# A change to a kernel

A Trainium2 kernel in Tile for eight cores. Each change is traced through the code before it is run; then its result is given, and at the end why.

## The inputs

From the reference program:

~~~python
D_MODEL = 1024
BATCH = 1
SEQ = 1024
DEPTH = 1
GRID_W = 64
HEAD_DIM = 64
NA_HEADS = 4
NA_ROWS_MAX = 8
NA_COLS = 16
SWA_Q_HEADS = 8
SWA_KV_HEADS = 2
SWA_WINDOW = 128
SWA_BLOCK = 128
POOL_WINDOWS = (2, 4, 8, 16)
POOL_GROUP_DIM = 64
D_A = NA_HEADS * HEAD_DIM
D_B = SWA_Q_HEADS * HEAD_DIM
D_BKV = SWA_KV_HEADS * HEAD_DIM
D_C = len(POOL_WINDOWS) * POOL_GROUP_DIM
D_MIX = D_A + D_B + D_C
D_IN = 3 * D_A + D_B + 2 * D_BKV + D_C
N_GROUPS = 4
EXPERTS_PER_GROUP = 8
N_EXPERTS = N_GROUPS * EXPERTS_PER_GROUP
TOP_K_INNER = 2
D_EXPERT = 256
RMS_EPS = 1e-6
kernel_name = 'hybrid_natten_swa_pool_hmoe_encoder'
_drawn_inputs = setup_float32
def setup_float32(seed: int = 0) -> dict:
    key = jax.random.key(0)
    ks = jax.random.split(key, 17)
    n = jax.random.normal
    f32 = jnp.float32
    return {
        'x': n(ks[0], (BATCH, SEQ, D_MODEL), f32),
        'norm1_g': 1.0 + 0.05 * n(ks[1], (DEPTH, D_MODEL), f32),
        'w_in': n(ks[2], (DEPTH, D_MODEL, D_IN), f32) * D_MODEL ** -0.5,
        'nat_bias': 0.2 * n(ks[3], (DEPTH, NA_HEADS, 2 * NA_ROWS_MAX - 1, 2 * NA_COLS - 1), f32),
        'swa_sink': n(ks[4], (DEPTH, SWA_Q_HEADS), f32),
        'pool_w': n(ks[5], (DEPTH, len(POOL_WINDOWS), POOL_GROUP_DIM, POOL_GROUP_DIM), f32) * POOL_GROUP_DIM ** -0.5,
        'pool_scale': 1.0 + 0.1 * n(ks[6], (DEPTH, D_C), f32),
        'w_out': n(ks[7], (DEPTH, D_MIX, D_MODEL), f32) * D_MIX ** -0.5,
        'norm2_g': 1.0 + 0.05 * n(ks[8], (DEPTH, D_MODEL), f32),
        'router_g_w': n(ks[9], (DEPTH, D_MODEL, N_GROUPS), f32) * D_MODEL ** -0.5,
        'router_g_b': 0.01 * n(ks[10], (DEPTH, N_GROUPS), f32),
        'router_e_w': n(ks[11], (DEPTH, D_MODEL, N_EXPERTS), f32) * D_MODEL ** -0.5,
        'router_e_b': 0.01 * n(ks[12], (DEPTH, N_EXPERTS), f32),
        'expert_w_gate': n(ks[13], (DEPTH, N_EXPERTS, D_MODEL, D_EXPERT), f32) * D_MODEL ** -0.5,
        'expert_w_up': n(ks[14], (DEPTH, N_EXPERTS, D_MODEL, D_EXPERT), f32) * D_MODEL ** -0.5,
        'expert_w_down': n(ks[15], (DEPTH, N_EXPERTS, D_EXPERT, D_MODEL), f32) * D_EXPERT ** -0.5,
        'final_g': 1.0 + 0.05 * n(ks[16], (D_MODEL,), f32),
    }
def setup_float32(seed=0):
    import zlib
    import numpy as np
    out = dict(_drawn_inputs(seed))
    spreads = {}
    factors = {'swa_sink': 2.83, 'router_g_b': 3.567, 'router_e_b': 5.039}
    for name, (base, spread) in spreads.items():
        noise = np.random.default_rng([zlib.crc32(name.encode()), seed]).standard_normal(out[name].shape)
        drawn = base * np.exp(spread * noise) if base else spread * noise
        out[name] = __import__('jax').numpy.asarray(drawn.astype(out[name].dtype))
    for name, factor in factors.items():
        out[name] = (out[name] * factor).astype(out[name].dtype)
    return out
def setup_inputs():
    return {k: jnp.asarray(v).astype(jnp.bfloat16) for k, v in setup_float32(0).items()}
~~~

## The kernel

This version passes the check below. Parts that the changes do not touch are left out, as marked.

~~~python
import contextlib
import numpy as np
import concourse.bass as bass
from concourse import mybir
from concourse.libnrt import PhysicalAddress, get_dma_mask_from_physical, logical_to_physical_core_id
F32 = mybir.dt.float32
BF = mybir.dt.bfloat16
U32 = mybir.dt.uint32
ALU = mybir.AluOpType
ACT = mybir.ActivationFunctionType
AX = mybir.AxisListType
NEG = -1.0e30
C = 22
H2 = C // 2
PIECES = 4
G8 = [list(range(8))]
def input_shard_spec():
    return {}
def _bf16(a):
    import ml_dtypes
    return np.ascontiguousarray(a.astype(ml_dtypes.bfloat16))
def _tables():
    absd = np.full((8, 128, 384), 1.0e30, np.float32)
    nam = np.full((8, 2, 64, 74), NEG, np.float32)
    pa = np.zeros((8, 128, 4, 128), np.float32)
    pe = np.zeros((8, 128, 4, 128), np.float32)
    cs = np.clip(np.arange(64) - 8, 0, 48)
    for c in range(8):
# ... lines 29 to 41 left out
        for g, w in enumerate((2, 4, 8, 16)):
            for t in range(128):
                T = c * 128 + t
# ... lines 45 to 54 left out
def kernel(tc, ins, outs):
    nc = tc.nc
    V, S, P, T, Y = nc.vector, nc.scalar, nc.gpsimd, nc.tensor, nc.sync
# ... lines 58 to 61 left out
    pa_d = nc.inline_tensor(_bf16(np.concatenate([pa_h, pe_h], axis=2)), name="pa")
# ... lines 63 to 65 left out
    cst = np.concatenate([eye, np.tile(np.arange(1, C + 1, dtype=np.float32), (128, 1)), np.tile(np.arange(8, dtype=np.float32), (128, 1))], axis=1)
    cst_d = nc.inline_tensor(np.ascontiguousarray(cst), name="cst")
    scr = nc.dram_tensor("biasrows", [4, 21, 64], BF)
# ... lines 69 to 74 left out
    ):
        def pA(shape, dt=F32, name="pA"):
            return ps.tile(shape, dt, name=name, tag="A", bufs=4)
        def pT(shape, dt=F32, name="pT"):
            return ps.tile(shape, dt, name=name, tag="T", bufs=2)
        def pO(shape, dt=F32, name="pO"):
            return ps.tile(shape, dt, name=name, tag="O", bufs=2)
        def sb(shape, dt, name, tag=None):
            return cp.tile(shape, dt, name=name, tag=tag or name)
        def wload(q, t, c0, n, lo=0, hi=8):
            return q.dma_start(
                out=t[:, lo:hi], in_=w_in[128 * lo : 128 * hi, c0 : c0 + n].rearrange("(c p) n -> p c n", p=128)
            )
        def after(dma, earlier, kind=mybir.DependencyClass.Sync):
            tc.add_manual_dep(dma.ins, earlier.ins.name, mybir.DependencyInfo(kind, mybir.DependencyReason.DATA))
        with tc.manual_schedule():
            def awake(n, tile):
                for i in range(n):
                    T.matmul(tile, lhsT=zero[:, 0:128], rhs=zero[:, 0 : tile.shape[-1]], start=True, stop=True)
# ... lines 94 to 98 left out
            oT = sb([128, 8, 128], BF, "oT")
            P.memset(kna[:].rearrange("p a b -> p (a b)").bitcast(F32), 0.0)
            exchange = contextlib.ExitStack()
            with tc.sbuf_pool(name="none", bufs=1):
                cc = exchange.enter_context(tc.collective(replica_groups=G8, shared_outs=[ksw[:], kna[:], ue_all[:]], sems=3))
                NOSYNC = mybir.DependencyClass.NoSync
# ... lines 105 to 137 left out
                nhalf = sb([128, 1], F32, "nhalf")
# ... lines 139 to 159 left out
                V.tensor_copy(out=g1f[:], in_=gtp1[:])
                def rstd_of(ss, name):
                    m = sb([128, 1], F32, name + "m")
                    if ss.shape[-1] == 1:
                        P.tensor_scalar(out=m[:], in0=ss[:], scalar1=1e-6, scalar2=None, op0=ALU.add)
                    elif ss.shape[-1] == 2:
                        P.tensor_scalar(out=m[:], in0=ss[:, 0:1], scalar1=ss[:, 1:2], scalar2=1e-6, op0=ALU.add, op1=ALU.add)
                    else:
                        P.tensor_scalar(out=ss[:, 3:4], in0=ss[:, 0:1], scalar1=ss[:, 1:2], scalar2=1e-6, op0=ALU.add, op1=ALU.add)
                        P.tensor_tensor(out=m[:], in0=ss[:, 2:3], in1=ss[:, 3:4], op=ALU.add)
                    r = sb([128, 1], F32, name)
                    P.tensor_tensor(out=r[:], in0=m[:], in1=nhalf[:], op=ALU.pow)
                    return r
# ... lines 173 to 200 left out
                def neighbours(window, own, first, needs, sem):
                    for arm in tc.SwitchCoreId([mybir.EngineType.Pool], n=128):
# ... lines 203 to 205 left out
                        for r in sorted(range(8), key=lambda r: abs(r - rank)):
# ... lines 207 to 211 left out
                            if r in needs(rank):
                                total += bin(get_dma_mask_from_physical(phys[r], phys[rank])).count("1")
                        cc.wait_inc(sem, total, acquire=[window[:]])
                def first_s(r):
                    return min(max(r - 1, 0), 5)
                def first_n(r):
                    return min(max(r - 2, 0), 3)
                def needs_s(r):
                    return range(first_s(r), first_s(r) + 3)
                def needs_n(r):
                    top = [min(max(row - 4, 0), 8) for row in (2 * r, 2 * r + 1)]
                    return range(top[0] // 2, (top[1] + 7) // 2 + 1)
# ... lines 224 to 236 left out
                def swa_bias(heads):
                    for h in heads:
                        if h < 4:
                            V.tensor_scalar(out=bias_s[:, h], in0=absd[:], scalar1=-(2.0 ** -(h + 1)), scalar2=None, op0=ALU.mult)
                        else:
                            S.mul(bias_s[:, h], absd[:], -(2.0 ** -(h + 1)))
                sinkf = sb([128, 8], F32, "sinkf")
                def swa_q(kvh):
                    qp = pA([128, 2, 128], name="qp")
                    for m in range(2):
                        for k in range(8):
                            T.matmul(qp[:, m], lhsT=wqb[:, kvh, k, 128 * m : 128 * m + 128], rhs=hT[:, k], start=k == 0, stop=k == 7)
                    for half in range(2):
                        o = qs[64 * kvh : 64 * kvh + 64, 4 * kvh : 4 * kvh + 4].rearrange("p (m t) f -> p t m f", t=2)[:, half]
                        V.scalar_tensor_tensor(out=o, in0=qp[64 * half : 64 * half + 64], scalar=0.125, in1=rb[64 * half : 64 * half + 64].unsqueeze(1).broadcast_to([64, 2, 128]), op0=ALU.mult, op1=ALU.mult)
                evac = []
                def natten_k():
                    kpa = pO([128, 2, 128], name="kpa")
                    for m in range(2):
                        for k in range(8):
                            T.matmul(kpa[:, m], lhsT=wkva[:, 0, k, 128 * m : 128 * m + 128], rhs=hT[:, k], start=k == 0, stop=k == 7)
                    return kpa
                def natten_v():
                    vpa = pO([128, 256], name="vpa")
                    for k in range(8):
                        T.matmul(vpa[:], lhsT=hT[:, k], rhs=wkva[:, 1, k], start=k == 0, stop=k == 7)
                    return vpa
                def natten_send(vpa):
                    evac.append(S.activation(out=kva[:, 256:512], in_=vpa[:], func=ACT.Copy, scale=rs1[:]))
                    wload(Y, wqa, 0, 256)
                def natten_exchange():
                    V.tensor_copy(out=kna[:, bass.ds((vpid >= 1) + (vpid >= 2) + (vpid >= 6) + (vpid >= 7), 1)], in_=kva[:].unsqueeze(1))
                    neighbours(kna, kva, first_n, needs_n, cc.sems[1])
                    d0 = 9 - ((pid >= 1) + (pid >= 2) + (pid >= 6) + (pid >= 7)) * 2
                    for i in range(2):
                        base = scr[0, bass.ds(d0 - i, 12), :]
                        src = bass.AP(base.tensor, base.offset + 33, [[1, 64], [21 * 64, 4], [1, 640]])
                        third = Y.dma_start(out=btr[64 * i : 64 * i + 64], in_=src)
                        for e in evac:
                            after(third, e)
                    for e in evac:
                        after(third, e)
                def natten_q():
                    qpa = pA([128, 2, 128], name="qpa")
                    for m in range(2):
                        for k in range(8):
                            T.matmul(qpa[:, m], lhsT=wqa[:, k, 128 * m : 128 * m + 128], rhs=hT[:, k], start=k == 0, stop=k == 7)
                    for half in range(2):
                        r = slice(64 * half, 64 * half + 64)
                        o = qn[r].rearrange("p (m t) f -> p t m f", t=2)[:, half]
                        V.scalar_tensor_tensor(out=o, in0=qpa[r], scalar=0.125, in1=rb[r].unsqueeze(1).broadcast_to([64, 2, 128]), op0=ALU.mult, op1=ALU.mult)
# ... lines 288 to 290 left out
                def late(out_, in_):
                    later.append(Y.dma_start(out=out_, in_=in_))
# ... lines 293 to 304 left out
                def w_out_load(hh):
                    late(wo[:, 2 * hh : 2 * hh + 2], w_out[256 * hh : 256 * hh + 256].rearrange("(c p) n -> p c n", p=128))
                def loads():
# ... lines 308 to 325 left out
                    for e in range(4):
                        late(wg[e][:], eg[bass.ds(pid + 8 * e, 1)].rearrange("o (c p) n -> p (o c) n", p=128))
                        late(wu[e][:], eu[bass.ds(pid + 8 * e, 1)].rearrange("o (c p) n -> p (o c) n", p=128))
                        late(wd[e][:], ed[bass.ds(pid + 8 * e, 1)].rearrange("o (c p) n -> p (o c) n", p=128))
                        if e < 2:
                            big.extend(later[-3:])
                    late(gf[:], bass.AP(ins["final_g"][:].tensor, 0, [[0, 128], [1, 1024]]))
                    for i in range(2, len(big)):
                        after(big[i], big[i - 2])
                    return later[-7]
                uo = sb([128, 256], BF, "uo")
                ue = sb([16, 256], BF, "ue")
# ... lines 338 to 340 left out
                def pool_u():
                    up = pO([128, 256], name="up")
                    for k in range(8):
                        T.matmul(up[:], lhsT=hT[:, k], rhs=wcu[:, k], start=k == 0, stop=k == 7)
                    S.activation(out=uo[:], in_=up[:], func=ACT.Copy, scale=rs1[:])
                def pool_edges():
                    uep = pO([16, 256], name="uep")
                    T.matmul(uep[:], lhsT=tri[:, 128:144], rhs=uo[:], start=True, stop=True)
                    ue_ready = S.copy(out=ue[:], in_=uep[:])
                    after(fourth[0], ue_ready)
                    inc = cc.remote_dma_broadcast_einops(ue_all[:], ue[:], remote_sem=cc.sems[2], repeat="R p f -> S (R p) f")
                    cc.wait_inc(cc.sems[2], inc, acquire=[ue_all[:]])
                pool = {}
                def pool_d():
                    dp = pA([64, 4, 128], name="dp")
                    for g in range(4):
                        gs = slice(64 * g, 64 * g + 64)
                        T.matmul(dp[:, g], lhsT=uo[:, gs], rhs=pa[:, g], start=True, stop=False)
                        T.matmul(dp[:, g, 0:8], lhsT=ue_all[:, gs], rhs=pet[:, g, 0:8], start=False, stop=False)
                        T.matmul(dp[:, g, 120:128], lhsT=ue_all[:, gs], rhs=pet[:, g, 8:16], start=False, stop=True)
                    pool["dp"] = dp
                def pool_out():
                    ocp = pA([128, 2, 128], name="ocp")
                    for g in range(4):
                        T.matmul(ocp[64 * (g % 2) : 64 * (g % 2) + 64, g // 2], lhsT=pw[:, g], rhs=dT[:, g], start=True, stop=True)
                    V.tensor_tensor(out=oT[:, 6:8], in0=ocp[:], in1=pscf.unsqueeze(2).broadcast_to([128, 2, 128]), op=ALU.mult)
                nm = sb([128, 16], F32, "nm")
                den = sb([128, 12], F32, "den")
                rden = sb([128, 12], F32, "rden")
                es = sb([128, 8], F32, "es")
                osb = sb([128, 768], BF, "osb")
                probs, outp = {}, {}
                def scores_s(pair):
                    pr = wk.tile([128, 768], BF, name="pr", tag="pr", bufs=4)
                    probs[pair] = pr
                    sps = []
                    for i in range(2):
                        sp = pA([128, 384], name="sp")
                        T.matmul(sp[:], lhsT=qs[:, 2 * pair + i], rhs=ksw[:, :, 0:128], start=True, stop=True)
                        sps.append(sp)
                    for i in range(2):
                        h = 2 * pair + i
                        sneg = wk.tile([128, 640], F32, name="sneg", tag="sneg", bufs=3)
                        m = nm[:, 4 + h : 5 + h]
                        V.tensor_tensor_reduce(out=sneg[:, 0:384], in0=sps[i][:], in1=bias_s[:, h], scale=-1.0, scalar=nsink[:, h : h + 1], op0=ALU.add, op1=ALU.min, accum_out=m)
                        S.activation(out=pr[:, 384 * i : 384 * i + 384], in_=sneg[:, 0:384], func=ACT.Exp, scale=-1.0, bias=m, accum_out=den[:, 4 + h : 5 + h])
                scn = {}
                def scores_n(h):
                    kc = 128 * (h // 2)
                    spa = pA([128, 384], name="spa")
                    spb = pA([128, 256], name="spb")
                    for sp, lo, n in ((spa, 0, 3), (spb, 3, 2)):
                        T.matmul(sp[:], lhsT=idb[:], rhs=btr[:, h, 128 * lo : 128 * (lo + n)].rearrange("p (a b) -> p a b", b=64)[:, :, ::-1], start=True, stop=False)
                        T.matmul(sp[:], lhsT=qn[:, h], rhs=kna[:, lo : lo + n, kc : kc + 128], start=False, stop=True)
                    sneg = wk.tile([128, 640], F32, name="sneg", tag="sneg", bufs=3)
                    scn[h] = spa, spb, sneg
                def softmax_n(h, part):
                    spa, spb, sneg = scn[h]
                    if part == 0:
                        V.tensor_tensor_reduce(out=sneg[:, 0:384], in0=spa[:], in1=namf[:, 0:384], scale=-1.0, scalar=3.0e38, op0=ALU.add, op1=ALU.min, accum_out=nm[:, 12 + h : 13 + h])
                    else:
                        V.tensor_tensor_reduce(out=sneg[:, 384:640], in0=spb[:], in1=namf[:, 384:640], scale=-1.0, scalar=nm[:, 12 + h : 13 + h], op0=ALU.add, op1=ALU.min, accum_out=nm[:, h : h + 1])
                        pr = wk.tile([128, 768], BF, name="pr", tag="pr", bufs=4)
                        probs[4 + h] = pr
                        S.activation(out=pr[:, 0:640], in_=sneg[:], func=ACT.Exp, scale=-1.0, bias=nm[:, h : h + 1], accum_out=den[:, h : h + 1])
                def turned(pair):
                    ptp = pT([128, 6, 128], BF, "ptp")
                    for b in range(6 if pair < 4 else 5):
                        T.transpose(ptp[:, b], probs[pair][:, 128 * b : 128 * b + 128], idb[:])
                    return ptp
                def evacuated(ptp, nblk, on_act):
                    pt = wk.tile([128, 6, 128], BF, name="pt", tag="pt", bufs=2)
                    if on_act:
                        S.copy(out=pt[:, 0:nblk], in_=ptp[:, 0:nblk])
                    else:
                        V.tensor_copy(out=pt[:, 0:nblk], in_=ptp[:, 0:nblk])
                    return pt
                def values_s(pair, pt):
                    for i in range(2):
                        h = 2 * pair + i
                        for b in range(3):
                            T.matmul(outp["s"][:, h], lhsT=pt[:, 3 * i + b], rhs=ksw[:, b, 128 + 64 * (h // 4) : 192 + 64 * (h // 4)], start=b == 0, stop=b == 2)
                def values_n(h, pt):
                    if h == 0:
                        outp["n"] = pO([128, 4, 64], name="op_n")
                    for b in range(5):
                        T.matmul(outp["n"][:, h], lhsT=pt[:, b], rhs=kna[:, b, 256 + 64 * h : 320 + 64 * h], start=b == 0, stop=b == 4)
                def normalized(o, lo, n):
                    V.tensor_tensor(out=osb[:, 64 * lo : 64 * (lo + n)].rearrange("p (a b) -> p a b", b=64), in0=o[:], in1=rden[:, lo : lo + n].unsqueeze(2).broadcast_to([128, n, 64]), op=ALU.mult)
                def transposed_out(lo, n):
                    otp = pA([128, 4, 128], BF, "otp")
                    for m in range(n // 2):
                        T.transpose(otp[:, m], osb[:, 64 * lo + 128 * m : 64 * lo + 128 * m + 128], idb[:])
                    V.tensor_copy(out=oT[:, lo // 2 : (lo + n) // 2], in_=otp[:, 0 : n // 2])
                dl = {}
                def project(n, ks):
                    lo, hi = parts[n]
                    if n not in dl:
                        dl[n] = pA([128, hi - lo], name="dl")
                    for k in ks:
                        k = k % 8
                        T.matmul(dl[n][:], lhsT=oT[:, k], rhs=wo[:, k, lo:hi], start=k == 2, stop=k == 7)
                parts = ((0, 512), (512, 768), (768, 1024))
                swa_bias(range(4))
                swa_q(0)
                kpa = natten_k()
                evac.append(V.tensor_tensor(out=kva[:, 0:256].rearrange("p (a b) -> p a b", a=2), in0=kpa[:], in1=rb[:].unsqueeze(1).broadcast_to([128, 2, 128]), op=ALU.mult))
                swa_bias(range(4, 8))
                V.tensor_copy(out=sinkf[:], in_=sink[:])
                scores_s(0)
                vpa = natten_v()
# ... lines 452 to 455 left out
                t0 = turned(0)
                p0 = evacuated(t0, 6, False)
                swa_q(1)
                t1 = turned(1)
                p1 = evacuated(t1, 6, True)
                outp["s"] = pO([128, 8, 64], name="op_s")
                awake(2, outp["s"][:].rearrange("p a b -> p (a b)"))
                scores_s(2)
                natten_q()
                scores_s(3)
                values_s(0, p0)
                values_s(1, p1)
                scores_n(0)
                t2 = turned(2)
                scores_n(1)
                softmax_n(0, 0)
                softmax_n(0, 1)
                p2 = evacuated(t2, 6, True)
                t3 = turned(3)
                softmax_n(1, 0)
                softmax_n(1, 1)
                scores_n(2)
                p3 = evacuated(t3, 6, False)
                pool_u()
                V.tensor_tensor(out=es[:], in0=nm[:, 4:12], in1=sinkf[:], op=ALU.add)
                S.activation(out=es[:], in_=es[:], func=ACT.Exp)
                softmax_n(2, 0)
                softmax_n(2, 1)
                scores_n(3)
                values_s(2, p2)
                t0 = turned(4)
                values_s(3, p3)
                pool_edges()
                exchange.close()
                t1 = turned(5)
                softmax_n(3, 0)
                softmax_n(3, 1)
                V.tensor_tensor(out=den[:, 4:12], in0=den[:, 4:12], in1=es[:], op=ALU.add)
                V.reciprocal(out=rden[:, 4:12], in_=den[:, 4:12])
                normalized(outp["s"], 4, 8)
                fill = pA([128, 512], name="fill")
                awake(2, fill[:])
                ts = pA([128, 4, 128], BF, "otp")
                for m in range(4):
                    T.transpose(ts[:, m], osb[:, 256 + 128 * m : 384 + 128 * m], idb[:])
                p0 = evacuated(t0, 5, False)
                S.copy(out=oT[:, 2:6], in_=ts[:])
                p1 = evacuated(t1, 5, False)
                values_n(0, p0)
                t2 = turned(6)
                p2 = evacuated(t2, 5, True)
                values_n(1, p1)
                t3 = turned(7)
                p3 = evacuated(t3, 5, False)
                dl[0] = pO([128, 512], name="dl")
                project(0, (2, 3))
                values_n(2, p2)
                project(0, (4,))
                values_n(3, p3)
                V.reciprocal(out=rden[:, 0:4], in_=den[:, 0:4])
                normalized(outp["n"], 0, 4)
                project(0, (5,))
                gtp = pA([128, 18], BF, "gtp")
                T.transpose(gtp[:], grow[:], idb[0:18, 0:18])
                S.copy(out=gcol[:], in_=gtp[:])
                pool_d()
                S.copy(out=dT[:], in_=pool["dp"][:])
                project(1, (2, 3, 4))
                transposed_out(0, 4)
                project(1, (5,))
                project(2, (2, 3))
                pool_out()
                project(2, (4, 5))
                project(0, (0, 1))
                project(1, (0, 1))
                project(2, (0, 1))
                project(0, (6, 7))
                project(1, (6, 7))
                project(2, (6, 7))
            xr_all = sb([128, 4, 2, 8, 4, C], BF, "xr_all", "wkva")
            xg_v = sb([128, 4, 8, 4, C], BF, "xg_v", "kva_all")
            xg_s = sb([128, 4, 8, 4, C], BF, "xg_s", "bias_s")
            cc = exchange.enter_context(tc.collective(replica_groups=G8, shared_outs=[xr_all[:]], sems=4))
            wrf = sb([128, 8, 36], F32, "wrf")
            whl = sb([128, 8, 72], BF, "whl")
            P.tensor_tensor(out=wrf[:], in0=wr[:], in1=g2f.unsqueeze(2).broadcast_to([128, 8, 36]), op=ALU.mult)
            P.tensor_copy(out=whl[:, :, 0:36], in_=wrf[:])
            P.tensor_tensor(out=whl[:, :, 36:72], in0=wrf[:], in1=whl[:, :, 0:36], op=ALU.subtract)
            x2 = sb([128, 1024], F32, "x2")
            dlb = sb([128, 1024], BF, "dlb")
            ss2 = sb([128, 4], F32, "ss2")
            dTt = sb([128, 8, 128], BF, "dTt")
            lgp = pA([128, 36], name="lgp")
            def logits(ks, rows, ends):
                for k in ks:
                    for j in range(2):
                        T.matmul(lgp[:], lhsT=rows[:, k], rhs=whl[:, k, 36 * j : 36 * j + 36], start=(rows is xTr and j == 0 and k == 0), stop=(ends and j == 1 and k == 7))
            dtps = {}
            def added(n):
                lo, hi = parts[n]
                V.tensor_tensor(out=x2[:, lo:hi], in0=dl[n][:], in1=xo[:, lo:hi], op=ALU.add)
            def rounded(n, on_act):
                lo, hi = parts[n]
                if on_act:
                    S.copy(out=dlb[:, lo:hi], in_=dl[n][:])
                else:
                    V.tensor_copy(out=dlb[:, lo:hi], in_=dl[n][:])
            def squared(n):
                lo, hi = parts[n]
                S.activation(out=junk[:, lo:hi], in_=x2[:, lo:hi], func=ACT.Square, scale=1.0 / 32.0, accum_out=ss2[:, n : n + 1])
            def turned_dl(ks):
                dtps[ks] = pT([128, 4, 128], BF, "dtp")
                for i, k in enumerate(ks):
                    T.transpose(dtps[ks][:, i], dlb[:, 128 * k : 128 * k + 128], idb[:])
            first, rest = tuple(range(4)), tuple(range(4, 8))
            logits(range(8), xTr, False)
            rounded(0, True)
            added(1)
            turned_dl(first)
            added(0)
            rounded(1, True)
            rounded(2, True)
            turned_dl(rest)
            V.tensor_copy(out=dTt[:, 0:4], in_=dtps[first][:])
            logits(first, dTt, False)
            squared(1)
            squared(0)
            added(2)
            V.tensor_copy(out=dTt[:, 4:8], in_=dtps[rest][:])
            squared(2)
            logits(rest, dTt, True)
            rs2 = rstd_of(ss2, "rs2")
            h2 = sb([128, 1024], BF, "h2")
            S.activation(out=h2[:], in_=x2[:], func=ACT.Copy, scale=rs2[:])
            lg = sb([128, 36], F32, "lg")
            V.scalar_tensor_tensor(out=l8[:, 0:4], in0=lgp[:, 0:4], scalar=rs2[:], in1=rb_[:, 0:4], op0=ALU.mult, op1=ALU.add)
            V.scalar_tensor_tensor(out=lg[:, 4:36], in0=lgp[:, 4:36], scalar=rs2[:], in1=rb_[:, 4:36], op0=ALU.mult, op1=ALU.add)
            gm = sb([128, 8], F32, "gm")
            V.max(out=gm[:], in_=l8[:])
            pen = sb([128, 4], F32, "pen")
            V.tensor_scalar(out=pen[:], in0=l8[:, 0:4], scalar1=gm[:, 0:1], scalar2=NEG, op0=ALU.is_lt, op1=ALU.mult)
            lm = sb([128, 32], F32, "lm")
            V.tensor_tensor(out=lm[:].rearrange("p (a b) -> p a b", a=4), in0=lg[:, 4:36].rearrange("p (a b) -> p a b", a=4), in1=pen[:].unsqueeze(2).broadcast_to([128, 4, 8]), op=ALU.add)
            em = sb([128, 8], F32, "em")
            V.max(out=em[:], in_=lm[:])
            Mb = sb([128, 32], BF, "Mb")
            V.tensor_scalar(out=Mb[:], in0=lm[:], scalar1=em[:, 1:2], scalar2=None, op0=ALU.is_ge)
            idle = pO([128, 512], name="idle")
            awake(6, idle[:])
            posp = pA([128, 32], name="posp")
            T.matmul(posp[:], lhsT=tri[:, 0:128], rhs=Mb[:], start=True, stop=True)
            novp = pA([1, 32], name="novp")
            T.matmul(novp[:], lhsT=onesb[:], rhs=Mb[:], start=True, stop=True)
            awake(2, idle[:])
            pos = sb([128, 32], F32, "pos")
            V.tensor_tensor(out=pos[:], in0=posp[:], in1=Mb[:], op=ALU.mult)
            ngm = sb([128, 1], F32, "ngm")
            S.mul(ngm[:], gm[:, 0:1], -1.0)
# ... lines 614 to 616 left out
            gsum = sb([128, 1], F32, "gsum")
            S.activation(out=gex[:], in_=l8[:, 0:4], func=ACT.Exp, bias=ngm[:], accum_out=gsum[:])
            eex = sb([128, 32], F32, "eex")
            S.activation(out=eex[:], in_=lm[:], func=ACT.Exp, bias=nem[:])
            D = sb([128, 32, C], BF, "D")
            def onehot(j):
                V.tensor_tensor(
                    out=D[:, 8 * j : 8 * j + 8], in0=pos[:, 8 * j : 8 * j + 8].unsqueeze(2).broadcast_to([128, 8, C]),
                    in1=iotaC.unsqueeze(1).broadcast_to([128, 8, C]), op=ALU.is_equal,
                )
            onehot(0)
            onehot(1)
            M = 8 * H2
# ... lines 630 to 633 left out
            def gate_up(j):
                gps = pA([128, 2, 2, 8, H2], name="gps")[:]
                ups = pA([128, 2, 2, 8, H2], name="ups")[:]
                for ps_, w in ((gps, wg[j]), (ups, wu[j])):
                    for m in range(2):
                        for k in range(8):
                            T.matmul(ps_[:, m], lhsT=w[:, k, 128 * m : 128 * m + 128], rhs=xr_all[:, j, k // 4, :, k % 4].rearrange("p s (h a) -> p h s a", h=2), start=k == 0, stop=k == 7)
                gu[j] = gps, ups
            def activated(j):
                gps, ups = gu[j]
                sg = wk.tile([128, 2, 2, 8, H2], F32, name="sg", tag="sneg", bufs=3)
                S.activation(out=sg[:], in_=gps, func=ACT.Silu)
                hx[j] = wk.tile([128, 2, 2, 8, H2], BF, name="hx", tag="hx")
                fl = "p m h s c -> p (m h s c)"
                V.tensor_tensor(out=hx[j][:].rearrange(fl), in0=sg[:].rearrange(fl), in1=ups.rearrange(fl), op=ALU.mult)
            last = None
            incs = []
            for j in range(4):
                if j == 3:
                    cc.wait_inc(cc.sems[0], incs[0], acquire=[xr_all[:, 0]])
                    gate_up(0)
                for i in range(8):
                    k = i // 2 + 4 * (i % 2)
                    gp = (pA, pT, pA, pO)[i % 4]([128, 8, C], name="gp")
                    T.matmul(gp[:], lhsT=h2[:, 128 * k : 128 * k + 128], rhs=D[:, 8 * j : 8 * j + 8], start=True, stop=True)
                    if i % 2:
                        last = S.activation(out=xg_s[:, j, :, k - 4], in_=gp[:], func=ACT.Copy, scale=g2f[:, k : k + 1])
                    else:
                        V.tensor_scalar(out=xg_v[:, j, :, k], in0=gp[:], scalar1=g2f[:, k : k + 1], scalar2=None, op0=ALU.mult)
                incs.append(sum(cc.remote_dma_broadcast_einops(
                    xr_all[:, j, h].rearrange("p s k c -> p s (k c)"), xg[:, j].rearrange("p s k c -> p s (k c)"),
                    remote_sem=cc.sems[j], rearrange="R p S f -> S p R f",
                ) for h, xg in enumerate((xg_v, xg_s))))
                if j < 2:
                    onehot(j + 2)
# ... lines 669 to 671 left out
            for j in range(1, 4):
                cc.wait_inc(cc.sems[j], incs[j], acquire=[xr_all[:, j]])
            exchange.close()
            after(held, last)
            ew = sb([128, 32], F32, "ew")
            esum = sb([128, 1], F32, "esum")
            V.tensor_tensor_reduce(out=ew[:], in0=eex[:], in1=Mb[:], scale=1.0, scalar=0.0, op0=ALU.mult, op1=ALU.add, accum_out=esum[:])
            wden = sb([128, 1], F32, "wden")
            V.tensor_tensor(out=wden[:], in0=esum[:], in1=gsum[:], op=ALU.mult)
            V.reciprocal(out=wden[:], in_=wden[:])
            W32 = sb([128, 32], F32, "W32")
            V.tensor_scalar(out=W32[:], in0=ew[:], scalar1=wden[:], scalar2=None, op0=ALU.mult)
            DW = sb([128, 4, 2, 8, H2], BF, "DW")
            for j in range(4):
                V.tensor_tensor(
                    out=DW[:, j].rearrange("p h s a -> p s h a"), in0=D[:, 8 * j : 8 * j + 8].rearrange("p s (h a) -> p s h a", h=2),
                    in1=W32[:, 8 * j : 8 * j + 8].unsqueeze(2).unsqueeze(3).broadcast_to([128, 8, 2, H2]),
                    op=ALU.mult,
                )
            gate_up(1)
            activated(0)
            WT = sb([8 * H2, 8, 128], BF, "WT")
            wtp = pT([8 * H2, 8, 128], BF, "wtp")
            for j in range(4):
                for hh in range(2):
# ... lines 697 to 701 left out
            P.tensor_tensor(out=x2h[:, 1], in0=x2[:], in1=x2h[:, 0], op=ALU.subtract)
            fin = sb([128, 8, 1024], BF, "fin", "wo")
            P.memset(fin[:, 1:8].rearrange("p a b -> p (a b)").bitcast(F32), 0.0)
            with tc.collective(replica_groups=G8, shared_outs=[y[:] for y in yr], sems=4) as cc:
                def down(j):
                    for hh in range(2):
                        for n in range(2):
                            yp = (pT, pO)[n]([M, 512], name="yp")
                            for m in range(2):
                                T.matmul(yp[:], lhsT=hx[j][:, m, hh], rhs=wd[j][:, m, 512 * n : 512 * n + 512], start=m == 0, stop=m == 1)
                            if n == 0:
                                V.tensor_copy(out=ys[j][:, hh, 0:512], in_=yp[:])
                            else:
                                S.copy(out=ys[j][:, hh, 512:1024], in_=yp[:])
                    return cc.remote_dma_broadcast_einops(yr[j][:], ys[j][:], remote_sem=cc.sems[j], rearrange="R (S a) h f -> S (R a) h f")
                incs = []
                for j in range(4):
                    incs.append(down(j))
                    if j < 2:
                        gate_up(j + 2)
                        activated(j + 2)
                for j in range(4):
                    cc.wait_inc(cc.sems[j], incs[j], acquire=[yr[j][:]])
            halves = ((0, 512), (512, 1024))
            mo = [pA([128, hi - lo], name="mo") for lo, hi in halves]
            for n, (lo, hi) in enumerate(halves):
                for i in range(2):
                    T.matmul(mo[n][:], lhsT=idb[:], rhs=x2h[:, i, lo:hi], start=i == 0, stop=False)
            for j in range(4):
                for n, (lo, hi) in enumerate(halves):
                    for hh in range(2):
                        T.matmul(mo[n][:], lhsT=WT[:, 2 * j + hh], rhs=yr[j][:, hh, lo:hi], start=False, stop=(j == 3 and hh == 1))
            novr = nc.values_load(nov[:], min_val=0, max_val=128)
            fw = [sb([128, 2048], BF, f"fw{i}", t)[:] for i, t in enumerate(("wg0", "wu0", "wd0"))]
            fb = sb([128, 2048], BF, "fb", "wg1")
            with tc.If(novr > C):
                wov = sb([128, 32], F32, "wov")
                V.tensor_scalar(out=wov[:], in0=pos[:], scalar1=C + 0.5, scalar2=None, op0=ALU.is_ge)
                V.tensor_tensor(out=wov[:], in0=wov[:], in1=W32[:], op=ALU.mult)
                fh = fb[:, 0:1024].rearrange("p (a b) -> p a b", a=8)
                fact = fb[:, 1024:1280]
                fat = fb[:, 1280:1536].rearrange("p (a b) -> p a b", a=2)
                V.memset(x2[:], 0.0)
                ftp = pT([128, 8, 128], BF, "ftp")
                for k in range(8):
                    T.transpose(ftp[:, k], h2[:, 128 * k : 128 * k + 128], idb[:])
                V.tensor_tensor(out=fh, in0=ftp[:], in1=g2f.unsqueeze(2).broadcast_to([128, 8, 128]), op=ALU.mult)
                with tc.For_i(0, 32, 1) as e:
                    for i, w in enumerate((eg, eu, ed)):
                        Y.dma_start(out=fw[i].rearrange("p (a b) -> p a b", a=(8, 8, 2)[i]), in_=w[bass.ds(e, 1)].rearrange("o (c p) n -> p (o c) n", p=128))
                    fgu = [pA([128, 256], name="fgu") for _ in range(2)]
                    for i in range(2):
                        wt = fw[i].rearrange("p (a b) -> p a b", a=8)
                        for k in range(8):
                            T.matmul(fgu[i][:], lhsT=fh[:, k], rhs=wt[:, k], start=k == 0, stop=k == 7)
                    fsg = wk.tile([128, 256], F32, name="fsg", tag="sneg", bufs=3)
                    S.activation(out=fsg[:], in_=fgu[0][:], func=ACT.Silu)
                    V.tensor_tensor(out=fact, in0=fsg[:], in1=fgu[1][:], op=ALU.mult)
                    fap = pT([128, 2, 128], BF, "fap")
                    for i in range(2):
                        T.transpose(fap[:, i], fact[:, 128 * i : 128 * i + 128], idb[:])
                    V.tensor_copy(out=fat, in_=fap[:])
                    fwc = wk.tile([128, 1], F32, name="fwc", tag="fwc")
                    V.tensor_copy(out=fwc[:], in_=wov[:, bass.ds(e, 1)])
                    wt = fw[2].rearrange("p (a b) -> p a b", a=2)
                    for n in range(2):
                        fy = pO([128, 512], name="fy")
                        xn = x2[:, 512 * n : 512 * n + 512]
                        for i in range(2):
                            T.matmul(fy[:], lhsT=fat[:, i], rhs=wt[:, i, 512 * n : 512 * n + 512], start=i == 0, stop=i == 1)
                        V.scalar_tensor_tensor(out=xn, in0=fy[:], scalar=fwc[:], in1=xn, op0=ALU.mult, op1=ALU.add)
                for n, (lo, hi) in enumerate(halves):
                    V.tensor_tensor(out=mo[n][:], in0=mo[n][:], in1=x2[:, lo:hi], op=ALU.add)
            ss3 = sb([128, 4], F32, "ss3")
            x3 = sb([128, 1024], F32, "x3", "kna")
            for n, (lo, hi) in enumerate(halves):
                S.activation(out=junk[:, lo:hi], in_=mo[n][:], func=ACT.Square, scale=1.0 / 32.0, accum_out=ss3[:, n : n + 1])
            for n, (lo, hi) in enumerate(halves):
                V.tensor_tensor(out=x3[:, lo:hi], in0=mo[n][:], in1=gf[:, lo:hi], op=ALU.mult)
            rs3 = rstd_of(ss3[:, 0:2], "rs3")
            of = sb([128, 1024], BF, "of", "bias_s")
            V.tensor_scalar(out=of[:, 0:640], in0=x3[:, 0:640], scalar1=rs3[:], scalar2=None, op0=ALU.mult)
            S.activation(out=of[:, 640:1024], in_=x3[:, 640:1024], func=ACT.Copy, scale=rs3[:])
            Y.dma_start(out=out[0:128, :], in_=of[:])
            with tc.collective(replica_groups=G8, shared_outs=[fin[:]], sems=PIECES) as cc:
                cut = [slice(1024 // PIECES * i, 1024 // PIECES * (i + 1)) for i in range(PIECES)]
                for arm in tc.SwitchCoreId([mybir.EngineType.Pool], n=128):
                    rank = arm.logical % 8
                    top = logical_to_physical_core_id(arm.logical - rank, 0)
                    if rank:
                        pa_ = PhysicalAddress.from_phys(top)
                        for i in range(PIECES):
                            cc.remote_dma(fin[:, rank, cut[i]], of[:, cut[i]], remote_sem=cc.sems[i], pid=pa_.pnc, routing_id=pa_.rid, dma_engine_mask=get_dma_mask_from_physical(arm.pa.phys, top))
                    else:
                        cc.wait_entry_barrier(synchronizes=[fin[:, 1:8]])
                        total = 0
                        for r in range(1, 8):
                            src = logical_to_physical_core_id(arm.logical + r, 0)
                            total += bin(get_dma_mask_from_physical(src, top)).count("1")
                        for i in range(PIECES):
                            cc.wait_inc(cc.sems[i], total, acquire=[fin[:, 1:8, cut[i]]])
            for i in range(PIECES):
                Y.dma_start(out=out[128:1024, cut[i]].rearrange("(r p) f -> p r f", r=7), in_=fin[:, 1:8, cut[i]])
~~~

## The check

Each version is built for the chip and then run in the instruction-level simulator with its race detector on. The run must end, and the outputs must be finite and agree with the reference within bounds. A version can fail by a data race, a semaphore race, a deadlock, NaN or inf, wrong values, a read of memory that it has not written, or a refusal by the build. The simulator fills memory that was never written with NaN and refuses most reads of bytes that still belong to an earlier tile. Tile gives a tile its slot at its first write; tiles of one tag take their slots in the order in which the code first writes them, while other ready work may be reordered; a deadlock over slots is found when the kernel is built.

## Change 1, to the kernel above

~~~diff
--- before.py
+++ after.py
@@ -475,57 +475,54 @@
                 softmax_n(1, 0)
                 softmax_n(1, 1)
                 scores_n(2)
+                V.tensor_tensor(out=es[:], in0=nm[:, 4:12], in1=sinkf[:], op=ALU.add)
+                S.activation(out=es[:], in_=es[:], func=ACT.Exp)
                 p3 = evacuated(t3, 6, False)
                 pool_u()
-                V.tensor_tensor(out=es[:], in0=nm[:, 4:12], in1=sinkf[:], op=ALU.add)
-                S.activation(out=es[:], in_=es[:], func=ACT.Exp)
                 softmax_n(2, 0)
                 softmax_n(2, 1)
+                values_s(2, p2)
+                values_s(3, p3)
                 scores_n(3)
-                values_s(2, p2)
                 t0 = turned(4)
-                values_s(3, p3)
                 pool_edges()
                 exchange.close()
                 t1 = turned(5)
-                softmax_n(3, 0)
-                softmax_n(3, 1)
                 V.tensor_tensor(out=den[:, 4:12], in0=den[:, 4:12], in1=es[:], op=ALU.add)
                 V.reciprocal(out=rden[:, 4:12], in_=den[:, 4:12])
                 normalized(outp["s"], 4, 8)
-                fill = pA([128, 512], name="fill")
-                awake(2, fill[:])
                 ts = pA([128, 4, 128], BF, "otp")
                 for m in range(4):
                     T.transpose(ts[:, m], osb[:, 256 + 128 * m : 384 + 128 * m], idb[:])
+                S.copy(out=oT[:, 2:6], in_=ts[:])
+                softmax_n(3, 0)
+                softmax_n(3, 1)
                 p0 = evacuated(t0, 5, False)
-                S.copy(out=oT[:, 2:6], in_=ts[:])
                 p1 = evacuated(t1, 5, False)
+                dl[0] = pO([128, 512], name="dl")
+                project(0, (2, 3, 4))
                 values_n(0, p0)
                 t2 = turned(6)
                 p2 = evacuated(t2, 5, True)
                 values_n(1, p1)
                 t3 = turned(7)
                 p3 = evacuated(t3, 5, False)
-                dl[0] = pO([128, 512], name="dl")
-                project(0, (2, 3))
+                project(0, (5,))
                 values_n(2, p2)
-                project(0, (4,))
+                project(1, (2, 3))
                 values_n(3, p3)
                 V.reciprocal(out=rden[:, 0:4], in_=den[:, 0:4])
                 normalized(outp["n"], 0, 4)
-                project(0, (5,))
                 gtp = pA([128, 18], BF, "gtp")
                 T.transpose(gtp[:], grow[:], idb[0:18, 0:18])
                 S.copy(out=gcol[:], in_=gtp[:])
                 pool_d()
                 S.copy(out=dT[:], in_=pool["dp"][:])
-                project(1, (2, 3, 4))
+                project(1, (4, 5))
                 transposed_out(0, 4)
-                project(1, (5,))
-                project(2, (2, 3))
+                project(2, (2, 3, 4))
                 pool_out()
-                project(2, (4, 5))
+                project(2, (5,))
                 project(0, (0, 1))
                 project(1, (0, 1))
                 project(2, (0, 1))
@@ -580,11 +577,14 @@
             logits(first, dTt, False)
             squared(1)
             squared(0)
+            partial = sb([128, 1], F32, "partial")
+            P.tensor_scalar(out=partial[:], in0=ss2[:, 0:1], scalar1=ss2[:, 1:2], scalar2=1e-6, op0=ALU.add, op1=ALU.add)
             added(2)
             V.tensor_copy(out=dTt[:, 4:8], in_=dtps[rest][:])
             squared(2)
             logits(rest, dTt, True)
-            rs2 = rstd_of(ss2, "rs2")
+            rs2 = sb([128, 1], F32, "rs2")
+            P.tensor_scalar(out=rs2[:], in0=ss2[:, 2:3], scalar1=partial[:], scalar2=-0.5, op0=ALU.add, op1=ALU.pow)
             h2 = sb([128, 1024], BF, "h2")
             S.activation(out=h2[:], in_=x2[:], func=ACT.Copy, scale=rs2[:])
             lg = sb([128, 36], F32, "lg")
@@ -722,13 +722,13 @@
                         activated(j + 2)
                 for j in range(4):
                     cc.wait_inc(cc.sems[j], incs[j], acquire=[yr[j][:]])
-            halves = ((0, 512), (512, 1024))
-            mo = [pA([128, hi - lo], name="mo") for lo, hi in halves]
-            for n, (lo, hi) in enumerate(halves):
+            cuts = [(256 * i, 256 * i + 256) for i in range(4)]
+            mo = [pA([128, hi - lo], name="mo") for lo, hi in cuts]
+            for n, (lo, hi) in enumerate(cuts):
                 for i in range(2):
                     T.matmul(mo[n][:], lhsT=idb[:], rhs=x2h[:, i, lo:hi], start=i == 0, stop=False)
             for j in range(4):
-                for n, (lo, hi) in enumerate(halves):
+                for n, (lo, hi) in enumerate(cuts):
                     for hh in range(2):
                         T.matmul(mo[n][:], lhsT=WT[:, 2 * j + hh], rhs=yr[j][:, hh, lo:hi], start=False, stop=(j == 3 and hh == 1))
             novr = nc.values_load(nov[:], min_val=0, max_val=128)
@@ -749,14 +749,15 @@
                 with tc.For_i(0, 32, 1) as e:
                     for i, w in enumerate((eg, eu, ed)):
                         Y.dma_start(out=fw[i].rearrange("p (a b) -> p a b", a=(8, 8, 2)[i]), in_=w[bass.ds(e, 1)].rearrange("o (c p) n -> p (o c) n", p=128))
-                    fgu = [pA([128, 256], name="fgu") for _ in range(2)]
+                    fgp = pT([128, 2, 256], name="fgu")
+                    fgu = [fgp[:, 0], fgp[:, 1]]
                     for i in range(2):
                         wt = fw[i].rearrange("p (a b) -> p a b", a=8)
                         for k in range(8):
-                            T.matmul(fgu[i][:], lhsT=fh[:, k], rhs=wt[:, k], start=k == 0, stop=k == 7)
+                            T.matmul(fgu[i], lhsT=fh[:, k], rhs=wt[:, k], start=k == 0, stop=k == 7)
                     fsg = wk.tile([128, 256], F32, name="fsg", tag="sneg", bufs=3)
-                    S.activation(out=fsg[:], in_=fgu[0][:], func=ACT.Silu)
-                    V.tensor_tensor(out=fact, in0=fsg[:], in1=fgu[1][:], op=ALU.mult)
+                    S.activation(out=fsg[:], in_=fgu[0], func=ACT.Silu)
+                    V.tensor_tensor(out=fact, in0=fsg[:], in1=fgu[1], op=ALU.mult)
                     fap = pT([128, 2, 128], BF, "fap")
                     for i in range(2):
                         T.transpose(fap[:, i], fact[:, 128 * i : 128 * i + 128], idb[:])
@@ -770,34 +771,44 @@
                         for i in range(2):
                             T.matmul(fy[:], lhsT=fat[:, i], rhs=wt[:, i, 512 * n : 512 * n + 512], start=i == 0, stop=i == 1)
                         V.scalar_tensor_tensor(out=xn, in0=fy[:], scalar=fwc[:], in1=xn, op0=ALU.mult, op1=ALU.add)
-                for n, (lo, hi) in enumerate(halves):
+                for n, (lo, hi) in enumerate(cuts):
                     V.tensor_tensor(out=mo[n][:], in0=mo[n][:], in1=x2[:, lo:hi], op=ALU.add)
-            ss3 = sb([128, 4], F32, "ss3")
+            ss3 = sb([128, 5], F32, "ss3")
             x3 = sb([128, 1024], F32, "x3", "kna")
-            for n, (lo, hi) in enumerate(halves):
+            for n, (lo, hi) in enumerate(cuts):
                 S.activation(out=junk[:, lo:hi], in_=mo[n][:], func=ACT.Square, scale=1.0 / 32.0, accum_out=ss3[:, n : n + 1])
-            for n, (lo, hi) in enumerate(halves):
                 V.tensor_tensor(out=x3[:, lo:hi], in0=mo[n][:], in1=gf[:, lo:hi], op=ALU.mult)
-            rs3 = rstd_of(ss3[:, 0:2], "rs3")
+                if n == 1:
+                    P.tensor_scalar(out=ss3[:, 4:5], in0=ss3[:, 0:1], scalar1=ss3[:, 1:2], scalar2=1e-6, op0=ALU.add, op1=ALU.add)
+                if n == 2:
+                    P.tensor_tensor(out=ss3[:, 4:5], in0=ss3[:, 4:5], in1=ss3[:, 2:3], op=ALU.add)
+            rs3 = sb([128, 1], F32, "rs3")
+            P.tensor_scalar(out=rs3[:], in0=ss3[:, 3:4], scalar1=ss3[:, 4:5], scalar2=-0.5, op0=ALU.add, op1=ALU.pow)
             of = sb([128, 1024], BF, "of", "bias_s")
-            V.tensor_scalar(out=of[:, 0:640], in0=x3[:, 0:640], scalar1=rs3[:], scalar2=None, op0=ALU.mult)
-            S.activation(out=of[:, 640:1024], in_=x3[:, 640:1024], func=ACT.Copy, scale=rs3[:])
+            for lo, hi, on_act in ((0, 256, False), (256, 512, True), (512, 896, False), (896, 1024, True)):
+                if on_act:
+                    S.activation(out=of[:, lo:hi], in_=x3[:, lo:hi], func=ACT.Copy, scale=rs3[:])
+                else:
+                    V.tensor_scalar(out=of[:, lo:hi], in0=x3[:, lo:hi], scalar1=rs3[:], scalar2=None, op0=ALU.mult)
             Y.dma_start(out=out[0:128, :], in_=of[:])
             with tc.collective(replica_groups=G8, shared_outs=[fin[:]], sems=PIECES) as cc:
                 cut = [slice(1024 // PIECES * i, 1024 // PIECES * (i + 1)) for i in range(PIECES)]
                 for arm in tc.SwitchCoreId([mybir.EngineType.Pool], n=128):
                     rank = arm.logical % 8
                     top = logical_to_physical_core_id(arm.logical - rank, 0)
+                    def engines(src):
+                        bits = [1 << b for b in range(32) if get_dma_mask_from_physical(src, top) >> b & 1]
+                        return sum(bits[:8])
                     if rank:
                         pa_ = PhysicalAddress.from_phys(top)
                         for i in range(PIECES):
-                            cc.remote_dma(fin[:, rank, cut[i]], of[:, cut[i]], remote_sem=cc.sems[i], pid=pa_.pnc, routing_id=pa_.rid, dma_engine_mask=get_dma_mask_from_physical(arm.pa.phys, top))
+                            cc.remote_dma(fin[:, rank, cut[i]], of[:, cut[i]], remote_sem=cc.sems[i], pid=pa_.pnc, routing_id=pa_.rid, dma_engine_mask=engines(arm.pa.phys))
                     else:
                         cc.wait_entry_barrier(synchronizes=[fin[:, 1:8]])
                         total = 0
                         for r in range(1, 8):
                             src = logical_to_physical_core_id(arm.logical + r, 0)
-                            total += bin(get_dma_mask_from_physical(src, top)).count("1")
+                            total += bin(engines(src)).count("1")
                         for i in range(PIECES):
                             cc.wait_inc(cc.sems[i], total, acquire=[fin[:, 1:8, cut[i]]])
             for i in range(PIECES):
~~~

### Trace

1. The hunks in order.
 - Attention tail: the `es` pair moves ahead of `p3`. `values_s(2/3)` move ahead of `scores_n(3)`. `softmax_n(3)` moves behind the `ts` transposes and copy. `fill` (tag A) is removed. `dl[0]` (tag O) is written before `op_n`, and the `project` calls are regrouped.
 - Second norm: `partial` and `rs2` are computed on Pool with `pow` and an immediate, and `rstd_of` is dropped.
 - Output sum: `mo` becomes four [128, 256] tiles of tag A.
 - Overflow branch: `fgu` becomes one [128, 2, 256] tile of tag T.
 - Final norm: `ss3` has 5 columns, column 4 a running sum, and `of` is written in four slices.
 - Final gather: `engines(src)` keeps at most 8 mask bits on both sides.

2. Tag O has 2 slots. Does `dl0` find a slot? `uep` is read by `S.copy(out=ue[:]...)` in `pool_edges`, before `project(0, (2, 3, 4))`. `op_n` takes the slot of `op_s`, whose last reader `normalized(outp["s"], 4, 8)` also precedes it. `idle` takes the slot of `op_n`, read by `normalized(outp["n"], 0, 4)`. No tile waits on a reader placed behind it.

3. Tag A has 4 slots. `scores_n(2)` takes two after `softmax_n(0)`, and `scores_n(3)` takes two after `softmax_n(1)`. `ts` needs one while spa3/spb3 are unread: `softmax_n(2, 0)` has already freed spa2. `dl1` takes spb2's, `gtp` spa3's and `dp` spb3's (freed by `softmax_n(3, ...)`). `otp` takes `ts`'s. At `dl2` the four are dl1, gtp, dp, otp; `S.copy(out=gcol[:]...)` has freed gtp. `ocp` takes dp's after the `dT` copy, and `lgp` takes otp's. All close.

4. Tag T has 2 slots and `pt` has 2. `turned(4)` needs t2 evacuated (`p2`), `turned(5)` needs `p3`, `turned(6)` the new `p0`, `turned(7)` the new `p1`; each stands earlier. The first natten `pt` needs `values_s(2, p2)` done, the second `values_s(3, p3)`, both earlier. For `pr` (4), `softmax_n(3, 1)` reuses the slot of pair 3, read by `turned(3)`. `sneg` is written in the same order as before.

5. Do engine queues form a cycle? Vector: softmax_n(1), es add, p3, softmax_n(2), den add, reciprocal, normalized, softmax_n(3), p0, p1. Tensor: values_s(2), values_s(3), scores_n(3), turned(4), uep, turned(5), ts, project(0). `normalized` waits for values_s(3), which waits for p3, earlier on Vector. `ts` waits for `normalized`. Scalar's `oT[:, 2:6]` copy waits for `ts`; its Exp for head 3 follows and is needed only by `turned(7)`. All edges point backwards in program order.

6. Are the moved reads written? `es` reads `nm[:, 4:12]`, filled by `scores_s(0..3)`, and `sinkf`, copied earlier. The den add touches columns 4 to 11 while head 3 later writes column 3. `project` with k = 2..5 reads `oT[:, 2:6]`, copied from `ts` first. `wo` is loaded by `w_out_load`, whose calls are in left-out lines; none lies between the old and new places of `project`, so each load still precedes it in the program.

7. Accumulation in `dl`: k order for n = 0 is 2,3,4,5,0,1,6,7; n = 1 gets 2,3 then 4,5; n = 2 gets 2,3,4 then 5. Each chunk appears once, start only at k = 2, stop at k = 7. Each `dl` has its own bank, so another group's start does not clear its bits. The `op_s` head groups share a bank but each ends before the next starts.

8. Norm 2: `partial` = ss2[0] + ss2[1] + 1e-6, after `squared(1)` and `squared(0)`. `rs2` = (ss2[2] + partial)^-0.5, after `squared(2)`. This is the value `rstd_of` gave, since Square's scale 1/32 yields the mean over 1024. Operands are SBUF fp32, so Pool may read them. Is an immediate `pow` legal on Pool? The passing code runs `ALU.pow` there only as tensor_tensor, though it uses tensor_scalar with pointer plus immediate there. The Trainium skill does not say whether the combination is refused; this remains the small risk. Space: `partial` replaces `rs2m`, and `rs3m` also goes.

9. `mo` needs all four A slots. `gate_up(3)`'s pair is freed by `activated(3)`; `posp` by `pos`; dl1, dl2 and lgp are read long before. `novp`'s reader is in left-out lines, while `nov` is loaded as a value. Each `mo` has 2 + 8 matmuls of 256 columns, start at i = 0, stop at j = 3, hh = 1. Spans 0:256 to 768:1024 cover 1024. No use of `halves` remains.

10. With A full, is any pA tile left in the branch? `fgu` was the only one and is now tag T. Its size is 2*256*4 = 2048 bytes, one bank. Group 1's start clears the bits of group 0, which has ended; "The four PSUM rules" in the Trainium skill's PSUM page says only bits are cleared, not data. Scalar's read of half 0 follows the matmuls in program order, and Tile orders same-bank accesses of two engines. T slots: ftp is freed by `fh`, fgp by the `fact` product, fap by the `fat` copy. Trips 0, 16 and 31 alternate alike.

11. Final norm: n = 0 writes ss3[0]; n = 1 puts ss0 + ss1 + eps in column 4; n = 2 adds ss2; after n = 3, `rs3` uses ss3[3] + ss3[4]. All five columns are written before being read. The in-place Pool add stays in its own partitions, so no Q7 core reads another's. Scalar and Vector both read `mo[n]`; the pair shares a bank and Tile orders it. The `if n == 2` term occurs once, so nothing is summed twice.

12. `of` slices 0:256, 256:512, 512:896, 896:1024 cover every column. Piece 3 (768:1024) reads bytes of both writers, and both precede the DMA.

13. Semaphores of the gather: sender r issues four DMAs with mask `engines(arm.pa.phys)`; the receiver sums popcounts of `engines(src)` for r = 1..7. Same function, same source core and same `top`, so with a 16-bit mask each gives 8, total 56 per semaphore, met only when all seven arrive. With a mask of 8 or fewer bits nothing changes. Could data be dropped by fewer engines? The mask picks the carriers. `top` is bound when `engines` is called in the same arm.

14. Nothing found fails. The riskiest new access is the four-bank `mo` set with the overflow branch behind it, closed by `fgp = pT([128, 2, 256], name="fgu")`; behind it comes the immediate `pow` on Pool, which rests on its legality. The forecast is a pass.

Verdict before the run: it passes the check (chance of passing: 84 in 100).

### Result

The version was refused by the build.

~~~text
AssertionError: tensor_scalar on nc.gpsimd: op0=add and op1=pow must each be one of bypass, add, subtract, mult, max, min, is_equal, is_gt, is_ge, is_le, is_lt, the Pool engine's TENSOR_SCALAR op set (neuron-cc: NCC_IXCG966 "Instruction engine check failed (Pool)"; a bit-vector op pair is a Vector-engine-only form there, NCC_IBIR766). not_equal and the bit-vector ops run on nc.vector.tensor_scalar; divide, pow, mod and abs_max on neither engine's tensor_scalar
~~~

## Trying a fix

The message refuses a `tensor_scalar` on `nc.gpsimd` whose `op0=add` is paired with `op1=pow`: `pow` is outside the Pool engine's TENSOR_SCALAR set, and the message rules it out for the Vector form too. Step 8 weighed this as a small risk without settling it. The change wrote the pair in the `rs2` line, which is built first, and repeated it in the `rs3` line, so both must be mended. The passing kernel's `rstd_of` takes the power on Pool with `tensor_tensor` and `nhalf`. The repair supplies the last add on its own and then that form of `pow`. The early sums in `partial` and `ss3[:, 4:5]` can stay, and the last add can go in place there, with no new tile. Moving to `V.tensor_scalar` would be refused as well.

~~~diff
--- before.py
+++ after.py
@@ -585,5 +585,6 @@
             logits(rest, dTt, True)
             rs2 = sb([128, 1], F32, "rs2")
-            P.tensor_scalar(out=rs2[:], in0=ss2[:, 2:3], scalar1=partial[:], scalar2=-0.5, op0=ALU.add, op1=ALU.pow)
+            P.tensor_tensor(out=partial[:], in0=partial[:], in1=ss2[:, 2:3], op=ALU.add)
+            P.tensor_tensor(out=rs2[:], in0=partial[:], in1=nhalf[:], op=ALU.pow)
             h2 = sb([128, 1024], BF, "h2")
             S.activation(out=h2[:], in_=x2[:], func=ACT.Copy, scale=rs2[:])
@@ -784,5 +785,6 @@
                     P.tensor_tensor(out=ss3[:, 4:5], in0=ss3[:, 4:5], in1=ss3[:, 2:3], op=ALU.add)
             rs3 = sb([128, 1], F32, "rs3")
-            P.tensor_scalar(out=rs3[:], in0=ss3[:, 3:4], scalar1=ss3[:, 4:5], scalar2=-0.5, op0=ALU.add, op1=ALU.pow)
+            P.tensor_tensor(out=ss3[:, 4:5], in0=ss3[:, 4:5], in1=ss3[:, 3:4], op=ALU.add)
+            P.tensor_tensor(out=rs3[:], in0=ss3[:, 4:5], in1=nhalf[:], op=ALU.pow)
             of = sb([128, 1024], BF, "of", "bias_s")
             for lo, hi, on_act in ((0, 256, False), (256, 512, True), (512, 896, False), (896, 1024, True)):
~~~

No `tensor_scalar` in the printed lines carries `pow` any more; both powers use the form that `rstd_of` built with. Each sum holds its parts and 1e-6 once, and `nhalf` served the old final norm, so it is still live. The in-place adds keep to their own partitions and add no tile. What remains is what the refusal may have hidden: four `mo` banks with an unprinted reader of `novp`, the moved `project` calls, and the halved DMA masks. A pass is likely. Chance of passing: 83 in 100.

The patched version passed the check.

The run confirms that the build accepts the patched lines and that the whole version passes the check; it was not run on a chip. The patch cures the fault for the check. It gives up the fusion of the last addition with the power at `rs2` and `rs3`, so each takes two Pool instructions. The early sums stay. Neither hunk was tested alone. The printed lines show no third place to mend. The lines that fill `nhalf` are left out, so its value is inferred from its use in `rstd_of` and from the pass.

## Why change 1 failed

The rule that decides the case comes from the build: an operation must belong to the set of the instruction that carries it, and acceptance by one Pool instruction does not extend to another. Before the change, `rstd_of` protected these lines. It used only additions in its `P.tensor_scalar` calls and took the power in a separate `P.tensor_tensor` with `nhalf`.

On a chip. The build refuses this version, so no program exists and nothing reaches a chip.

The trace in hindsight. Step 8 looked at the `rs2` line and asked the right question: "Is an immediate `pow` legal on Pool?" It then left it as "the small risk". It treated two separately seen facts, pow in `tensor_tensor` and pointer plus immediate in `tensor_scalar`, as near support for their combination. An operation accepted by one instruction was assumed likely for another.

The printed `rstd_of` argued against that. It keeps a `[128, 1]` tile, `nhalf`, as the exponent. An allowed immediate power would have made the tile unnecessary there, and in the first and last branches it could also have been fused with the preceding addition. In the two-column branch both operations of the `tensor_scalar` are already additions.

Step 5 said that the Exp for head 3 is needed only by `turned(7)`. It also writes `den[:, 3]`, which `V.reciprocal(out=rden[:, 0:4], in_=den[:, 0:4])` reads; that reader stands later too, so no cycle follows from the slip.

Step 11 used the `rs3` line without testing its operations. Step 14 ranked the `mo` slots as the riskiest access, although step 10 had closed them by a line and the power had no closing line. Its statement that nothing found fails, and its forecast of a pass, were wrong. The patched version passed with the four `mo` tiles unchanged.

To carry over. When a change folds an operation into another instruction, check every operation against the set of that instruction on its engine. Here pow in a Pool `tensor_tensor` does not carry over to `tensor_scalar`, on Pool or on Vector. A constant tile such as `nhalf`, kept where an immediate would do, is a reason to suspect that the fused form is refused.
